# A change to a kernel

A Trainium2 kernel in Tile for eight cores. Each change is traced through the code before it is run; then its result is given, and at the end why.

## The inputs

From the reference program:

~~~python
D_MODEL = 2048
BATCH = 1
SEQ = 256
DEPTH = 2
N_MIXERS = 4
HEAD_DIM = 128
GROUP_WIDTH = D_MODEL // N_MIXERS
MIX_WIDTH = N_MIXERS * GROUP_WIDTH
N_HEADS = GROUP_WIDTH // HEAD_DIM
Q_BLOCK = 128
ROPE_THETA = 10000.0
RMS_EPS = 1e-6
NEG_INF = -1e30
CMP_LEN = 32
CMP_STRIDE = 16
CMP_HIDDEN = HEAD_DIM
SEL_LEN = 64
SEL_TOPN = 16
WINDOW = 512
FORCED_BONUS = 1e6
MLA_Q_RANK = 384
MLA_KV_RANK = 128
MLA_NOPE = 128
MLA_ROPE = 64
MLA_V = 128
IN_WIDTH = sum(width for _, width in IN_SPLITS)
kernel_name = "hybrid_sb_nsa_fox_mla_layer"
_drawn_inputs = setup_float32
def setup_float32(seed: int = 0) -> dict:
    key = jax.random.key(0)
    ks = jax.random.split(key, 17)
    f32 = jnp.float32
    def normal(k, shape, scale):
        return jax.random.normal(k, shape, f32) * scale
    def gain(k, shape):
        return 1.0 + 0.02 * jax.random.normal(k, shape, f32)
    flat = CMP_LEN * HEAD_DIM
    return {
        "x": normal(ks[0], (BATCH, SEQ, D_MODEL), 1.0),
        "pre_norm_g": gain(ks[1], (DEPTH, D_MODEL)),
        "post_norm_g": gain(ks[2], (DEPTH, D_MODEL)),
        "w_in": normal(ks[3], (DEPTH, D_MODEL, IN_WIDTH), D_MODEL ** -0.5),
        "b_in": normal(ks[4], (DEPTH, IN_WIDTH), 0.02),
        "w_out": normal(ks[5], (DEPTH, MIX_WIDTH, D_MODEL), MIX_WIDTH ** -0.5),
        "fox_forget_bias": jax.random.uniform(ks[6], (DEPTH, N_HEADS), f32, 1.0, 4.0),
        "nsa_cmp_pos_k": normal(ks[7], (DEPTH, CMP_LEN, HEAD_DIM), 0.02),
        "nsa_cmp_w1_k": normal(ks[8], (DEPTH, flat, CMP_HIDDEN), flat ** -0.5),
        "nsa_cmp_w2_k": normal(ks[9], (DEPTH, CMP_HIDDEN, HEAD_DIM), CMP_HIDDEN ** -0.5),
        "nsa_cmp_pos_v": normal(ks[10], (DEPTH, CMP_LEN, HEAD_DIM), 0.02),
        "nsa_cmp_w1_v": normal(ks[11], (DEPTH, flat, CMP_HIDDEN), flat ** -0.5),
        "nsa_cmp_w2_v": normal(ks[12], (DEPTH, CMP_HIDDEN, HEAD_DIM), CMP_HIDDEN ** -0.5),
        "mla_q_norm_g": gain(ks[13], (DEPTH, MLA_Q_RANK)),
        "mla_w_uq": normal(ks[14], (DEPTH, MLA_Q_RANK, N_HEADS * (MLA_NOPE + MLA_ROPE)), MLA_Q_RANK ** -0.5),
        "mla_kv_norm_g": gain(ks[15], (DEPTH, MLA_KV_RANK)),
        "mla_w_ukv": normal(ks[16], (DEPTH, MLA_KV_RANK, N_HEADS * (MLA_NOPE + MLA_V)), MLA_KV_RANK ** -0.5),
    }
def setup_float32(seed=0):
    import zlib
    import numpy as np
    out = dict(_drawn_inputs(seed))
    spreads = {}
    factors = {'nsa_cmp_pos_k': 64.0, 'nsa_cmp_pos_v': 20.152, 'mla_q_norm_g': 8.0, 'mla_kv_norm_g': 8.0}
    for name, (base, spread) in spreads.items():
        noise = np.random.default_rng([zlib.crc32(name.encode()), seed]).standard_normal(out[name].shape)
        drawn = base * np.exp(spread * noise) if base else spread * noise
        out[name] = jnp.asarray(drawn.astype(out[name].dtype))
    for name, factor in factors.items():
        out[name] = (out[name] * factor).astype(out[name].dtype)
    return out
def setup_inputs():
    return {k: jnp.asarray(v).astype(jnp.bfloat16) for k, v in setup_float32(0).items()}
~~~

## The kernel

This version passes the check below. Parts that the changes do not touch are left out, as marked.

~~~python
from contextlib import ExitStack
import numpy as np
from concourse import mybir, bass
BF = mybir.dt.bfloat16
FH = mybir.dt.float16
F32 = mybir.dt.float32
ACTF = mybir.ActivationFunctionType
ALU = mybir.AluOpType
AX = mybir.AxisListType
ET = mybir.EngineType
D = 2048
S = 256
EPS = 1e-6
NEG = -1e30
SCALE = 128 ** -0.5
MSCALE = 192 ** -0.5
def input_shard_spec():
    return {"w_out": (None, None, ("core_a", "core_b", "hbm"))}
def _consts():
    import ml_dtypes
    i = np.arange(128)
    ident = np.eye(128)
# ... lines 23 to 69 left out
def kernel(tc, ins, outs):
    with tc.manual_schedule():
        _body(tc, ins, outs)
GROUP = [list(range(8))]
CW = 1152
SEG = [(0, 128), (128, 384)]
def _body(tc, ins, outs):
# ... lines 77 to 86 left out
    P = es.enter_context(tc.sbuf_pool(name="pers", bufs=1))
    W = es.enter_context(tc.sbuf_pool(name="work", bufs=1))
    PS = es.enter_context(tc.psum_pool(name="ps", bufs=1))
    T, V, A, G, Y = nc.tensor, nc.vector, nc.scalar, nc.gpsimd, nc.sync
# ... lines 91 to 93 left out
    ident = P.tile([128, 128], BF, name="ident")
    growA = P.tile([32, 128], BF, name="growA")
    xn_t = P.tile([128, 4160], BF, name="xn", tag="xn")
# ... lines 97 to 100 left out
    wsrc = P.tile([128, 512], BF, name="wsrc")
# ... lines 102 to 112 left out
    def bounded(e, lo, hi):
        return nc.s_assert_within(e, lo, hi, skip_runtime_bounds_check_because="a closed form of the core index, all 8 values listed")
    oF = bounded(a_ * 1536 + b_ * 3852 + a_ * b_ * 4 + p_ * 256 - a_ * b_ * p_ * 256 + 512, 512, 5904)
    Wt = [P.tile([128, 16, CW], BF, name="Wt")] * 2
    wout = [P.tile([128, 16, 256], BF, name=f"wout{l}") for l in range(2)]
    brow = [P.tile([128, CW], BF, name=f"brow{l}") for l in range(2)]
    fbrow = [P.tile([128, 2], BF, name=f"fbrow{l}") for l in range(2)]
    SYNC = mybir.DependencyInfo(mybir.DependencyClass.Sync, mybir.DependencyReason.DATA)
    def wload(l, c0, n, off, parts=2, eng=None, after=None, depth=0):
        kk = 16 // parts
        for q in range(parts):
            src = w_in[l, q * kk * 128:(q + 1) * kk * 128, bass.ds(off, n)].rearrange("(k p) c -> p k c", p=128)
            i = (eng or Y).dma_start(out=Wt[l][:, q * kk:(q + 1) * kk, c0:c0 + n], in_=src)
            dep(i, after)
            if depth and len(chain) >= depth:
                dep(i, chain[-depth])
            chain.append(i)
        return i
    chain = []
    def dep(i, after):
        if after is not None:
            tc.add_manual_dep(i.ins, after.ins.name, SYNC, reason="keep the DMA queues short")
    wload(0, 0, 256, oF)
    growB = P.tile([12, 128], BF, name="growB")
# ... lines 137 to 141 left out
    consts = P.tile([128, 384], BF, name="consts")
    trigt = P.tile([128, 4, 256], FH, name="trigt")
    ctabt = P.tile([128, 2, 16], F32, name="ctabt")
    identh = P.tile([128, 128], FH, name="identh")
    identf = P.tile([128, 128], F32, name="identf")
    onesf = P.tile([128, 128], F32, name="onesf")
    G.memset(onesf[:], 1.0)
    ones = P.tile([128, 128], BF, name="ones")
    G.memset(ones[:], 1.0)
    epsc = P.tile([128, 1], F32, name="epsc")
    G.memset(epsc[:], EPS)
    gcolA = P.tile([128, 32], F32, name="gcolA")
    gcolB = P.tile([128, 12], F32, name="gcolB")
    xown = P.tile([128, 2, 256], BF, name="xown")
    pgrow = P.tile([128, 256], BF, name="pgrow")
    xg = [P.tile([128, 16, 256], FH, name=f"xg{l}") for l in range(2)]
    ssq = [P.tile([128, 2], F32, name=f"ssq{l}") for l in range(2)]
    rbc = P.tile([128, 256], F32, name="rbc")
    rcol = P.tile([128, 2], F32, name="rcol")
    scol = P.tile([128, 2], F32, name="scol")
    lnms = P.tile([128, 2], F32, name="lnms")
    std = P.tile([128, 256], FH, name="std")
    kc = [P.tile([128, 16], FH, name=f"kc{l}") for l in range(2)]
    kcall = [P.tile([128, 8, 16], FH, name=f"kcall{l}") for l in range(2)]
    mix = [P.tile([128, 2, 256], FH, name=f"mix{l}") for l in range(2)]
    mixalls = [[P.tile([128, 8, 256], FH, name=f"mixall{l}{a}") for a in range(2)] for l in range(2)]
    x1all = P.tile([128, 8, 512], FH, name="x1all")
    yb = P.tile([128, 2, 256], FH, name="yb")
    yo = P.tile([128, 2, 256], FH, name="yo")
    sto = P.tile([128, 4], F32, name="sto")
    sta = P.tile([128, 2], F32, name="sta")
    staall = P.tile([128, 8, 2], F32, name="staall")
    x1own = P.tile([128, 2, 256], FH, name="x1own")
    vnat = P.tile([128, 2, 256], FH, name="vnat")
    sg = P.tile([128, 2, 256], FH, name="sg")
    rs = P.tile([128, 2], F32, name="rs")
    st = P.tile([128, 3, 2], F32, name="st")
    yall = [P.tile([128, 8, 256], FH, name=f"yall{j}") for j in range(2)]
    stall = P.tile([128, 8, 4], F32, name="stall")
    aux = [P.tile([128, 4096], BF, name="aux")] * 2
    aux2 = [P.tile([128, 128], BF, name=f"aux2{l}") for l in range(2)]
    prow = P.tile([32, 128], BF, name="prow")
    def bcast_rows(col, name):
        ps = PS.tile([128, 256], F32, name=name, tag="z", bufs=3)
        for b in range(2):
            dg = W.tile([128, 128], F32, name="dg", tag="dg", bufs=2)
            V.tensor_scalar(dg[:], identf[:], col[:, b:b + 1], None, ALU.mult)
            mm(ps[:, b * 128:(b + 1) * 128], onesf[:], dg[:], start=True, stop=True)
        return ps
    def rsq_col(dst, src):
        act(dst, src, ACTF.Ln, bias=epsc[:], scale=1.0 / D)
        act(dst, dst, ACTF.Exp, scale=-0.5)
    def rcp1(t):
        act(t, t, ACTF.Ln, bias=1.0)
        act(t, t, ACTF.Exp, scale=-1.0)
    def rstd_cols(l):
        act(lnms[:], ssq[l][:], ACTF.Ln, bias=epsc[:], scale=1.0 / D)
        act(rcol[:], lnms[:], ACTF.Exp, scale=-0.5)
        act(scol[:], lnms[:], ACTF.Exp, scale=0.5)
    def rstd_mm():
        ps = bcast_rows(rcol, "msbc")
        ps2 = PS.tile([1, 256], F32, name="stdp", tag="z", bufs=3)
        for b in range(2):
            mm(ps2[:, b * 128:(b + 1) * 128], scol[:, b:b + 1], identf[:], start=True, stop=True)
        return ps, ps2
    def rstd_rows(pp=None):
        ps, ps2 = pp or rstd_mm()
        V.tensor_copy(rbc[:], ps[:])
        V.tensor_copy(std[0:1, :], ps2[:])
# ... lines 211 to 214 left out
    def warm(n):
        ps = PS.tile([128, 512], F32, name="warm", tag="z", bufs=3)
        for i in range(n):
            mm(ps[:], wsrc[:, 0:128], wsrc[:], start=True, stop=True)
    warm(8)
    def layer(l, arm, cc):
        kcsem = cc.sems[l]
        w = Wt[l]
        C = lambda k: consts[:, co[arm][k][0]:co[arm][k][0] + co[arm][k][1]]
        class Grp:
            def __init__(self, cols, joint=True, tag="ip"):
                self.ps = PS.tile([128, 2, 256], F32, name="ip", tag=tag, bufs=(2 if tag == "ip" else 1))
                self.cols, self.joint, self.open = cols, joint, set()
            def mains(self, u, k0=0, k1=16, src=None):
                c, g = self.cols[u], 0 if self.joint else u
                for k in range(k0, k1):
                    mm(self.ps[:, u, :], w[:, k, c:c + 128], (xg[l] if src is None else src)[:, k, :], start=g not in self.open, stop=False)
                    self.open.add(g)
            def bias(self, u, stop):
                c = self.cols[u]
                mm(self.ps[:, u, :], brow[l][:, c:c + 128], std[:], start=False, stop=stop)
            def finish(self):
                for u in range(len(self.cols)):
                    self.bias(u, u == len(self.cols) - 1)
            def evac(self, dst, u0=0, n=2, scale=None):
                rb = rbc[:].unsqueeze(1).to_broadcast([128, n, 256])
                if scale is None:
                    V.tensor_tensor(dst, self.ps[:, u0:u0 + n, :], rb, ALU.mult)
                else:
                    V.scalar_tensor_tensor(dst, self.ps[:, u0:u0 + n, :], scale, rb, ALU.mult, ALU.mult)
        class VGrp:
            def __init__(self, pieces, nb=False):
                self.nb, self.ps, self.pc, o = nb, [None, None], [], 0
                for c, n in pieces:
                    self.pc.append((c, n, o))
                    o += n
                self.n = o
                if o > 256:
                    self.sb = W.tile([128, 2, o - 256], F32, name="smb", tag="smb")
            def mains(self, b, k0=0, k1=16, src=None):
                start = self.ps[b] is None
                if start:
                    self.ps[b] = PS.tile([128, 512], F32, name="ip", **(dict(tag="o", bufs=1) if self.nb and b else dict(tag="ip", bufs=2)))
                for k in range(k0, k1):
                    for c, n, o in self.pc:
                        mm(self.ps[b][:, o:o + n], (xg[l] if src is None else src)[:, k, b * 128:(b + 1) * 128], w[:, k, c:c + n], start=start, stop=False)
                        start = False
            def finish(self, b):
                s1, ps, n = std[:, b * 128:(b + 1) * 128], self.ps[b], self.n
                if self.nb:
                    mm(ps[:, 256:258], s1, fbrow[l][:], start=False, stop=False)
                for c, m, o in self.pc:
                    mm(ps[:, o:o + m], s1, brow[l][:, c:c + m], start=False, stop=(o + m == n))
                if n > 256:
                    V.tensor_scalar(self.sb[:, b, :], ps[:, 256:n], rcol[:, b:b + 1], None, ALU.mult)
                act(vnat[:, b, :], ps[:, 0:256], ACTF.Copy, scale=rcol[:, b:b + 1])
        class Gate:
            def __init__(self, c):
                self.c, self.g = c, [None, None]
                self.gu = W.tile([128, 2, 256], FH, name="gu", tag="gu")
            def mm(self, u, k0=0, k1=16):
                if k0 == 0:
                    self.g[u] = Grp((self.c + 128 * u,))
                self.g[u].mains(0, k0, k1)
                if k1 == 16:
                    self.g[u].finish()
            def ev(self, u):
                self.g[u].evac(self.gu[:, u:u + 1, :], 0, 1, scale=None if arm == 0 else 0.5)
            def unit(self, u):
                self.mm(u)
                self.ev(u)
            def sig(self, u):
                e = W.tile([128, 256], F32, name="ge", tag="ge", bufs=2)
                if arm == 0:
                    act(e[:], self.gu[:, u, :], ACTF.Exp, scale=-1.0)
                    rcp1(e[:])
                else:
                    act(e[:], self.gu[:, u, :], ACTF.Tanh)
                return e
            def mul(self, u, e):
                if arm == 0:
                    V.tensor_tensor(sg[:, u, :], self.gu[:, u, :], e[:], ALU.mult)
                else:
                    V.scalar_tensor_tensor(sg[:, u, :], e[:], 1.0, self.gu[:, u, :], ALU.add, ALU.mult)
            def silu(self, u):
                self.mul(u, self.sig(u))
        def x_phase(g, third):
            def use(k0, k1, src=None):
                for k in range(k0, k1):
                    g.mains(0, k, k + 1, src)
                    g.mains(1, k, k + 1, src)
                    if l == 1:
                        third(k, k + 1, src)
            if l == 0:
                V.tensor_copy(identh[:], ident[:])
                pst = PS.tile([128, 32], BF, name="tg", tag="t", bufs=2)
                T.transpose(pst[:], growA[:], ident[0:32, 0:32])
                V.tensor_copy(gcolA[:], pst[:])
                ssp = W.tile([128, 2, 2], F32, name="ssp", tag="ssp")
                junk = W.tile([128, 2, 1024], BF, name="junk", tag="b4a")
                def stats(b, h):
                    xs = xn[:, b, h * 1024:(h + 1) * 1024]
                    if b:
                        act(junk[:, b, :], xs, ACTF.Square, accum_out=ssp[:, b, h:h + 1])
                    else:
                        V.scalar_tensor_tensor(junk[:, b, :], xs, 1.0, xs, ALU.mult, ALU.mult, accum_out=ssp[:, b, h:h + 1])
                xT = xTs[0] = W.tile([128, 16, 256], BF, name="xT", tag="yt")
                for k2 in range(8):
                    pst = PS.tile([128, 2, 256], BF, name="tx", **(dict(tag="z", bufs=3) if k2 % 2 else dict(tag="t", bufs=2)))
# ... lines 324 to 327 left out
                    ks = slice(2 * k2, 2 * k2 + 2)
                    act(xT[:, ks, :], pst[:], ACTF.Copy)
                    for k in range(2 * k2, 2 * k2 + 2):
                        V.tensor_scalar(xg[0][:, k, :], xT[:, k, :], gcolA[:, k:k + 1], None, ALU.mult)
                    if k2 < 4:
                        warm(1)
# ... lines 334 to 345 left out
                pst = PS.tile([128, 32], BF, name="tg", tag="t", bufs=2)
                T.transpose(pst[:, 0:12], growB[:], ident[0:12, 0:12])
                V.tensor_copy(gcolB[:], pst[:, 0:12])
            else:
# ... lines 350 to 359 left out
                ps = PS.tile([128, 256], F32, name="rsbc", tag="z", bufs=3)
                for b in range(2):
                    dg = W.tile([128, 128], FH, name="dgh", tag="dgh", bufs=2)
# ... lines 363 to 365 left out
                rsb = W.tile([128, 256], FH, name="rsb", tag="rsb")
                V.tensor_copy(rsb[:], ps[:])
                sa = W.tile([128, 2], F32, name="sa", tag="sa")
                yt = W.tile([128, 16, 256], FH, name="yt", tag="yt")
                ytv = yt[:].rearrange("p (r j) t -> p r j t", j=2)
                for j in range(2):
                    cc.wait_inc(cc.sems[6 + j], 16, acquire=[yall[j][:]])
                cc.wait_inc(cc.sems[8], 16, acquire=[stall[:]])
                for i, (r0, n) in enumerate(((0, 1), (1, 1), (2, 2), (4, 2), (6, 2))):
                    for j in range(2):
                        V.tensor_tensor(ytv[:, r0:r0 + n, j, :], yall[j][:, r0:r0 + n, :], rsb[:].unsqueeze(1).to_broadcast([128, n, 256]), ALU.mult)
                    if i == 4:
                        pp = rstd_mm()
                    use(2 * r0, 2 * (r0 + n), yt)
                    if i == 1:
                        V.reduce_sum(st[:, 1:3, :].rearrange("p s b -> p (s b)"), stall[:].rearrange("p r f -> p f r"), axis=AX.X)
                        V.tensor_tensor(sa[:], st[:, 2, :], rs[:], ALU.mult)
                        V.scalar_tensor_tensor(sa[:], st[:, 1, :], 2.0, sa[:], ALU.mult, ALU.add)
# ... lines 384 to 387 left out
                for q in range(4):
                    if q == 2:
                        rstd_rows(pp)
                    V.tensor_tensor(xg[1][:, 4 * q:4 * q + 4, :], yt[:, 4 * q:4 * q + 4, :], xg[1][:, 4 * q:4 * q + 4, :], ALU.add)
        def send_x1():
            if l == 1:
                pst = PS.tile([128, 512], FH, name="tyo", tag="t", bufs=2)
                for b in range(2):
                    for j in range(2):
                        T.transpose(pst[:, b * 256 + j * 128:b * 256 + j * 128 + 128], yo[:, j, b * 128:(b + 1) * 128], identh[:])
                for b in range(2):
                    V.scalar_tensor_tensor(x1own[:, b, :], pst[:, b * 256:(b + 1) * 256], rs[:, b:b + 1], xown[:, b, :], ALU.mult, ALU.add)
                cc.remote_dma_broadcast_einops(x1all[:], x1own[:].rearrange("p b c -> p (b c)"), remote_sem=cc.sems[9], repeat="R p f -> S p R f")
        def next_x():
            if l == 0:
                for k in range(16):
                    G.tensor_scalar(xg[1][:, k, :], xTs[0][:, k, :], gcolA[:, 16 + k:17 + k], None, ALU.mult)
        def brows(pieces):
            for c, n, off in pieces:
                (G if l else Y).dma_start(out=brow[l][0:1, c:c + n], in_=b_in[l:l + 1, bass.ds(off, n)])
        def ld_out(l, after=None):
            for q in range(2):
                i = Y.dma_start(out=wout[l][:, q * 8:(q + 1) * 8, :], in_=w_out[l, q * 1024:(q + 1) * 1024, :].rearrange("(k p) c -> p k c", p=128))
                dep(i, after)
        def ld_misc():
            G.dma_start(out=xown[:], in_=x[0, :, bass.ds(pid * 256, 256)].rearrange("(b p) c -> p b c", p=128))
            G.dma_start(out=pgrow[:], in_=post[1:2, bass.ds(pid * 256, 256)].to_broadcast([128, 256]))
        def pv(o, wt, v0, v1, first, last):
            mm(o, v0, wt[:, 0:256], start=first, stop=False)
            mm(o[:, 128:256], v1, wt[:, 256:384], start=False, stop=last)
        def zqk(q, k, more=None, klo=None, tag="z", bufs=3):
            ps = PS.tile([128, 384], F32, name="zq", tag=tag, bufs=bufs)
# ... lines 420 to 430 left out
        def smax(ps, sm=None):
            nm = W.tile([128, 2], F32, name="nm", tag="nm", bufs=4)
            if sm is None:
                sm = W.tile([128, 2], F32, name="sm2", tag="sm2", bufs=4)[:]
            pr = W.tile([128, 384], FH, name="pr", tag="pr", bufs=4)
            for i, (s0, s1) in enumerate(SEG):
                V.reduce_max(nm[:, i:i + 1], ps[:, s0:s1], axis=AX.X, negate=True)
            for i, (s0, s1) in enumerate(SEG):
                act(pr[:, s0:s1], ps[:, s0:s1], ACTF.Exp, bias=nm[:, i:i + 1], accum_out=sm[:, i:i + 1])
            return pr, sm
        def norm(pr, sm):
            V.reciprocal(sm, sm)
            for i, (s0, s1) in enumerate(SEG):
                V.tensor_scalar(pr[:, s0:s1], pr[:, s0:s1], sm[:, i:i + 1], None, ALU.mult)
        def ptrans(pr, on_act=False):
            pst = PS.tile([128, 384], FH, name="tp", tag="t", bufs=2)
            for c in range(3):
                T.transpose(pst[:, c * 128:(c + 1) * 128], pr[:, c * 128:(c + 1) * 128], identh[:])
            wt = W.tile([128, 384], FH, name="pT", tag="pT", bufs=4)
            if on_act:
                act(wt[:], pst[:], ACTF.Copy)
            else:
                V.tensor_copy(wt[:], pst[:])
            return wt
        VN = lambda b, a: vnat[:, b, a * 128:(a + 1) * 128]
        send_kc = lambda: cc.remote_dma_broadcast_einops(kcall[l][:], kc[l][:], remote_sem=kcsem, repeat="R p f -> S p R f")
        got_kc = lambda: cc.wait_inc(kcsem, 16, acquire=[kcall[l][:]])
        def no_kc():
            G.memset(kc[l][:], 0.0)
            send_kc()
        def heads_out(ws, gt, os=None):
            for a in range(2):
                o = PS.tile([128, 256], F32, name="o", tag="z", bufs=3) if os is None else os[a]
                ws(a, o)
                V.tensor_tensor(mix[l][:, a, :], o[:], sg[:, a, :], ALU.mult)
                cc.remote_dma_broadcast_einops(mixalls[l][a][:], mix[l][:, a, :], remote_sem=cc.sems[2 + 2 * l + a], repeat="R p f -> S p R f")
        def sb_arm():
            if l == 0:
# ... lines 469 to 487 left out
                def lt():
                    wload(1, 896, 256, p_ * 256 + 1536, after=gates[1])
                    wload(1, 640, 256, p_ * 256 + 1024, after=gates[1])
                    ld_out(1, gates[1])
# ... lines 492 to 495 left out
            kk = W.tile([128, 2, 256], FH, name="kk", tag="kk")
            ct = W.tile([128, 1, 256], FH, name="ct", tag="ct")
# ... lines 498 to 502 left out
            pst = PS.tile([128, 32], BF, name="tpos", tag="t", bufs=2)
            T.transpose(pst[:], prow[:], ident[0:32, 0:32])
            posT = W.tile([128, 32], BF, name="posT", tag="posT")
            V.tensor_copy(posT[:], pst[:])
            w2r = W.tile([128, 128], BF, name="w2r", tag="w2r")
            V.tensor_scalar(w2r[:, 0:64], aux2[l][:, 64:128], -1.0, None, ALU.mult)
            V.tensor_copy(w2r[:, 64:128], aux2[l][:, 0:64])
            blk = W.tile([128, 32, 15], FH, name="blk", tag="blk")
# ... lines 511 to 517 left out
            qs = W.tile([128, 2, 256], FH, name="qs", tag="qs")
            g2.evac(qs[:], scale=SCALE)
            psc = PS.tile([128, 64], F32, name="psc", tag="o", bufs=1)
            for t in range(32):
                mm(psc[:, 0:15], w1[:, t, :], blk[:, t, :], start=(t == 0), stop=(t == 31))
            ce = W.tile([128, 15], F32, name="ce", tag="ce")
            act(ce[:], psc[:, 0:15], ACTF.Exp, scale=-1.0)
            rcp1(ce[:])
            ch = W.tile([128, 15], FH, name="ch", tag="ch")
# ... lines 527 to 529 left out
            for a in range(2):
                ps = PS.tile([128, 384], F32, name="zt", tag="z", bufs=3)
# ... lines 532 to 536 left out
            for a in range(2):
                nz = W.tile([128, 384], F32, name="nz", tag="nz", bufs=2)
# ... lines 539 to 544 left out
            c1 = W.tile([128, 15], F32, name="c1", tag="c1")
            c2 = W.tile([128, 15], F32, name="c2", tag="c2")
# ... lines 547 to 554 left out
            for a in range(2):
                act(nzs[a][:], nzs[a][:], ACTF.Exp, scale=-1.0)
            for a in range(2):
                act(nzs[a][:], nzs[a][:], ACTF.Ln, bias=1.0)
                sp = W.tile([128, 384], FH, name="sp", tag="sp", bufs=2)
# ... lines 560 to 564 left out
            for a in range(2):
# ... lines 566 to 570 left out
                wt = W.tile([128, 384], FH, name="w", tag="pT", bufs=4)
# ... lines 572 to 583 left out
        def fox_arm():
# ... lines 585 to 598 left out
                def lt():
                    wload(1, 256, 256, p_ * 256 + 3852, after=gates[1])
                    wload(1, 776, 256, p_ * 256 + 5392, after=gates[1])
                    ld_out(1, gates[1])
# ... lines 603 to 608 left out
            kk = W.tile([128, 2, 256], FH, name="kk", tag="kk")
# ... lines 610 to 616 left out
            fa = W.tile([128, 2, 2], F32, name="fa", tag="fa")
            act(fa[:], fv, ACTF.Abs)
            act(fa[:], fa[:], ACTF.Exp, scale=-1.0)
            act(fa[:], fa[:], ACTF.Ln, bias=1.0)
            tanh_set()
            fm = W.tile([128, 2, 2], F32, name="fm", tag="fm")
            V.tensor_scalar(fm[:], fv, -1.0, 0.0, ALU.mult, ALU.max)
            V.tensor_tensor(fm[:], fm[:], fa[:], ALU.add)
            nb = W.tile([128, 2, 2, 128], FH, name="nb", tag="nb")
# ... lines 626 to 632 left out
            qs = W.tile([128, 2, 256], FH, name="qs", tag="qs")
            g2.evac(qs[:], scale=SCALE)
            gt = Gate(776)
            gt.unit(0)
# ... lines 637 to 639 left out
                def more(ps):
                    ut = C("ut")
                    mm(ps[:, 0:128], nb[:, 0, a, :], ut[:, 0:128], start=False, stop=False)
                    mm(ps[:, 128:384], nb[:, 0, a, :], ut, start=False, stop=False)
                    mm(ps[:, 256:384], nb[:, 1, a, :], ut[:, 0:128], start=False, stop=False)
# ... lines 645 to 652 left out
        def tail(gt, prs):
            norm(*prs[0])
            norm(*prs[1])
            gt.ev(1)
            ws = [ptrans(prs[0][0]), ptrans(prs[1][0])]
            gt.mul(1, gt.sig(1))
            heads_out(lambda a, o: pv(o, ws[a], VN(0, a), VN(1, a), True, True), gt)
        def mla_arm():
# ... lines 661 to 665 left out
            def ld_up(after=None):
                dep(Y.dma_start(out=wuq, in_=ins["mla_w_uq"][l, :, bass.ds(p_ * 384, 384)].rearrange("(k p) c -> p k c", p=128)), after)
                dep(Y.dma_start(out=wukv, in_=ins["mla_w_ukv"][l, :, bass.ds(p_ * 512, 512)]), after)
# ... lines 669 to 677 left out
                def lt():
                    wload(1, 640, 256, p_ * 256 + 6480, after=gates[1])
                    ld_out(1, gates[1])
# ... lines 681 to 684 left out
            wr = W.tile([128, 3, 2, 2, 64], BF, name="wr", tag="wr")
# ... lines 686 to 692 left out
            Uq = W.tile([128, 4, 256], F32, name="Uq", tag="b4a")
            sq = W.tile([128, 4, 256], FH, name="sq", tag="b2a")
# ... lines 695 to 702 left out
            psr = PS.tile([128, 2, 256], F32, name="mr", tag="z", bufs=3)
            for k in range(3):
                mm(psr[:, 0, :], ones[:], sq[:, k, :], start=(k == 0), stop=(k == 2))
            rq = W.tile([128, 2, 256], F32, name="rq", tag="rq")
            act(rq[:, 0, :], psr[:, 0, :], ACTF.Ln, bias=epsc[:], scale=1.0 / 384)
            act(rq[:, 0, :], rq[:, 0, :], ACTF.Exp, scale=-0.5)
            g2b.mains(0, 10, 16)
            g2b.bias(0, True)
# ... lines 711 to 714 left out
            mm(psr[:, 1, :], ones[:], sq[:, 3, :], start=True, stop=True)
            act(rq[:, 1, :], psr[:, 1, :], ACTF.Ln, bias=epsc[:], scale=1.0 / 128)
            act(rq[:, 1, :], rq[:, 1, :], ACTF.Exp, scale=-0.5)
            g3.mains(0, 8, 16)
            g3.finish()
            cn = W.tile([128, 4, 256], FH, name="cn", tag="cn")
            cnl = W.tile([128, 4, 256], FH, name="cnl", tag="b4b")
            hl = l == 0
            gi = [4 + 3 * l, 5 + 3 * l, 6 + 3 * l, 10 + l]
            for ks in ((0, 1, 2), (3,)):
                for k in ks:
                    V.scalar_tensor_tensor((Uq if hl else cn)[:, k, :], Uq[:, k, :], gcolB[:, gi[k]:gi[k] + 1], rq[:, k // 3, :], ALU.mult, ALU.mult)
                    if hl:
                        act(cn[:, k, :], Uq[:, k, :], ACTF.Copy)
                if hl:
                    for k in ks:
                        V.tensor_tensor(cnl[:, k, :], Uq[:, k, :], cn[:, k, :], ALU.subtract)
            tanh_set()
            QK = [(cn, k) for k in range(3)] + [(cnl, k) for k in range(3) if hl]
            KK = [cn] + ([cnl] if hl else [])
            kro = W.tile([128, 1, 256], FH, name="kro", tag="kro")
            g3.evac(kro[:], 0, 1)
            ps = PS.tile([128, 2, 256], F32, name="mqr", tag="z", bufs=3)
# ... lines 738 to 740 left out
            qr = W.tile([128, 256], FH, name="qr", tag="qr")
            t1 = W.tile([128, 2, 256], F32, name="t1", tag="t1", bufs=2)
            def rope2(hi, ps, tr):
                V.tensor_tensor(t1[:], ps[:], tr, ALU.mult)
                V.tensor_tensor(hi[:], t1[:, 0, :], t1[:, 1, :], ALU.add)
            rope2(qr, ps, trigt[:, 2:4, :])
            ps = PS.tile([128, 2, 256], F32, name="mq", tag="z", bufs=3)
# ... lines 748 to 750 left out
            qn = W.tile([128, 2, 256], FH, name="qn", tag="qn")
            qnl = W.tile([128, 2, 256], FH, name="qnl", tag="qnl")
            act(qn[:], ps[:], ACTF.Copy, scale=MSCALE)
            if hl:
                V.scalar_tensor_tensor(qnl[:], ps[:], MSCALE, qn[:], ALU.mult, ALU.subtract)
            ps = PS.tile([128, 2, 256], F32, name="mk", tag="z", bufs=3)
# ... lines 757 to 759 left out
            kn = W.tile([128, 2, 256], FH, name="kn", tag="kn")
            knl = W.tile([128, 2, 256], FH, name="knl", tag="knl")
            act(kn[:], ps[:], ACTF.Copy)
            V.tensor_tensor(knl[:], ps[:], kn[:], ALU.subtract)
            ps = PS.tile([128, 2, 256], F32, name="mkr", tag="t", bufs=2)
            for t, name in enumerate(("dup2", "rot2")):
                mm(ps[:, t, :], C(name), kro[:, 0, :], start=True, stop=True)
            kr = W.tile([128, 256], FH, name="kr", tag="kr")
            t1 = W.tile([128, 2, 256], F32, name="t1", tag="t1", bufs=2)
            rope2(kr, ps, trigt[:, 0:2, :])
            ps = PS.tile([128, 2, 256], F32, name="mv", tag="t", bufs=2)
            wvv = wukv.rearrange("p (a t c) -> p a t c", a=2, t=2)[:, :, 1, :]
            for b in range(2):
                mm(ps[:, b, :].rearrange("p (a c) -> p a c", a=2), cn[:, 3, b * 128:(b + 1) * 128], wvv, start=True, stop=True)
            act(vnat[:], ps[:], ACTF.Copy)
            send_x1()
            gt = Gate(640)
            gt.unit(0)
            e0 = gt.sig(0)
            prs = []
            for a in range(2):
                def more(ps):
                    h = slice(64 * a, 64 * a + 64)
                    mm(ps[:, 0:128], qr[h, 0:128], kr[h, 0:128], start=False, stop=False)
                    mm(ps[:, 128:384], qr[h, 128:256], kr[h, 0:256], start=False, stop=False)
                    if hl:
                        mm(ps[:, 0:128], qnl[:, a, 0:128], kn[:, a, 0:128], start=False, stop=False)
                        mm(ps[:, 128:384], qnl[:, a, 128:256], kn[:, a, 0:256], start=False, stop=False)
                prs.append(smax(zqk(qn[:, a, :], kn[:, a, :], more, knl[:, a, :])))
            gt.mm(1)
            gt.mul(0, e0)
            got_kc()
            if l == 0:
                wload(1, 0, 256, 5904, depth=2)
                wload(1, 256, 384, 6160, depth=2)
            tail(gt, prs)
        def nsa_arm():
            if l == 0:
                wload(0, 256, 524, 2816, parts=4)
            brows([(0, 256, p_ * 256 + 2048), (256, 524, 2816), (780, 256, p_ * 256 + 3340)])
            if l == 0:
                Y.dma_start(out=consts[:], in_=bigd[1, :, :])
                Y.dma_start(out=trigt[:], in_=trigd[0, :, :, :])
                wload(0, 780, 256, p_ * 256 + 3340)
                ld_out(0)
                ld_misc()
            else:
                wload(1, 518, 262, 3078, after=gates[0])
                def lt():
                    wload(1, 780, 256, p_ * 256 + 3340, after=gates[1])
                    ld_out(1, gates[1])
                late[0] = lt
            no_kc()
            g1 = Grp((0, 128))
            g2 = Grp((256, 512))
            x_phase(g1, lambda k0, k1, src: g2.mains(0, k0, k1, src))
            next_x()
            tanh_set()
            qq = W.tile([128, 2, 256], FH, name="qq", tag="qq")
            g1.finish()
            g1.evac(qq[:])
            g2.mains(1, 0, 10)
            rt = W.tile([128, 4, 256], FH, name="rt", tag="b2a")
            def rope(dst, src, ti):
                ps = PS.tile([128, 2, 256], F32, name="rp", tag="z", bufs=3)
                for i in range(2):
                    mm(ps[:, i, :], C("rot"), src[:, i, :], start=True, stop=True)
                t1 = W.tile([128, 2, 256], FH, name="nt1", tag="nt1")
                t2 = W.tile([128, 2, 256], FH, name="nt2", tag="nt2")
                V.tensor_tensor(t1[:], src[:], trigt[:, ti:ti + 1, :].to_broadcast([128, 2, 256]), ALU.mult)
                V.tensor_tensor(t2[:], ps[:], trigt[:, ti + 1:ti + 2, :].to_broadcast([128, 2, 256]), ALU.mult)
                V.tensor_tensor(dst, t1[:], t2[:], ALU.add)
            rope(rt[:, 0:2, :], qq, 2)
            g2.mains(1, 10, 16)
            g2.finish()
            kk = W.tile([128, 2, 256], FH, name="kk", tag="kk")
            g2.evac(kk[:])
            vg = VGrp([(384, 128), (640, 140)])
            vg.mains(0, 0, 6)
            rope(rt[:, 2:4, :], kk, 0)
            vg.mains(0, 6, 16)
            vg.finish(0)
            sums = W.tile([128, 2, 2, 2], F32, name="sums", tag="sums")
            prs = [[None, None], [None, None]]
            for a in range(2):
                prs[0][a] = smax(zqk(rt[:, a, :], rt[:, 2, :]), sums[:, 0, a, :])
            vg.mains(1)
            vg.finish(1)
            send_x1()
            be = W.tile([128, 2, 12], F32, name="be", tag="be")
            act(be[:], vg.sb[:], ACTF.Tanh, scale=0.5)
            bg = W.tile([128, 3, 2, 2], F32, name="bg", tag="bg")
            V.tensor_scalar(be[:, :, 0:6], be[:, :, 0:6], pcol[:, 0:1], None, ALU.mult)
            V.scalar_tensor_tensor(be[:, :, 0:6], be[:, :, 6:12], pcol[:, 1:2], be[:, :, 0:6], ALU.mult, ALU.add)
            V.tensor_scalar(bg[:], be[:, :, 0:6].rearrange("p b (h t) -> p t h b", t=3), 0.5, 0.5, ALU.mult, ALU.add)
            zw = [zqk(rt[:, a, :], rt[:, 3, :], **({} if a == 0 else dict(tag="o", bufs=1))) for a in range(2)]
            def norms(t):
                V.reciprocal(sums[:, t, :, :], sums[:, t, :, :])
                V.tensor_tensor(sums[:, t, :, :], sums[:, t, :, :], bg[:, t + 1, :, :], ALU.mult)
                for a in range(2):
                    pr = prs[t][a][0]
                    for i, (s0, s1) in enumerate(SEG):
                        V.tensor_scalar(pr[:, s0:s1], pr[:, s0:s1], sums[:, t, a, i:i + 1], None, ALU.mult)
            norms(0)
            for a in range(2):
                prs[1][a] = smax(zw[a], sums[:, 1, a, :])
            gt = Gate(780)
            gt.mm(0)
            ws = [[None, None], [None, None]]
            ws[0][0] = ptrans(prs[0][0][0])
            ws[1][0] = ptrans(prs[0][1][0], True)
            bgr = W.tile([128, 2, 2], F32, name="bgr", tag="bgr")
            V.tensor_tensor(bgr[:], bg[:, 0, :, :], C("rv").unsqueeze(1).to_broadcast([128, 2, 2]), ALU.mult)
            gt.mm(1, 0, 8 if l else 16)
            gt.ev(0)
            e0 = gt.sig(0)
            if l == 0:
                norms(1)
            os = [PS.tile([128, 256], F32, name="o", tag="z", bufs=3) for a in range(2)]
            got_kc()
            pst = PS.tile([128, 128], FH, name="tvc", tag="t", bufs=2)
            T.transpose(pst[0:16, :], kcall[l][:, 1, :], identh[:])
            vc = W.tile([16, 128], FH, name="vc", tag="vc")
            psc = PS.tile([128, 2, 2, 16], F32, name="zc", tag="z", bufs=3)
            for a in range(2):
                for b in range(2):
                    mm(psc[:, a, b, :], rt[:, a, b * 128:(b + 1) * 128], kcall[l][:, 0, :], start=True, stop=False)
                    mm(psc[:, a, b, :], ident[:], C("mcmp")[:, b * 16:b * 16 + 16], start=False, stop=True)
            if l == 0:
                gt.ev(1)
            cm = W.tile([128, 2, 2], F32, name="cm", tag="cm")
            V.reduce_max(cm[:], psc[:], axis=AX.X)
            cz = W.tile([128, 2, 2, 16], F32, name="cz", tag="cz")
            V.tensor_tensor(cz[:], psc[:], cm[:].unsqueeze(3).to_broadcast([128, 2, 2, 16]), ALU.subtract)
            act(vc[:], pst[0:16, :], ACTF.Copy)
            act(cz[:], cz[:], ACTF.Exp)
            if l == 1:
                norms(1)
                gt.mm(1, 8, 16)
            gt.mul(0, e0)
            ws[0][1] = ptrans(prs[1][0][0], True)
            ws[1][1] = ptrans(prs[1][1][0], True)
            cs = W.tile([128, 2, 2], F32, name="cs", tag="cs")
            V.reduce_sum(cs[:], cz[:], axis=AX.X)
            V.reciprocal(cs[:], cs[:])
            V.tensor_tensor(cs[:], cs[:], bgr[:], ALU.mult)
            cp = W.tile([128, 2, 2, 16], FH, name="cp", tag="cp")
            V.tensor_tensor(cp[:], cz[:], cs[:].unsqueeze(3).to_broadcast([128, 2, 2, 16]), ALU.mult)
            for a in range(2):
                pv(os[a], ws[a][0], VN(0, 0), VN(1, 0), True, False)
            pst = PS.tile([128, 512], FH, name="tcp", tag="t", bufs=2)
            for a in range(2):
                for b in range(2):
                    T.transpose(pst[0:16, a * 256 + b * 128:a * 256 + b * 128 + 128], cp[:, a, b, :], identh[:])
            if l == 1:
                gt.ev(1)
            cpT = W.tile([16, 512], FH, name="cpT", tag="cpT")
            V.tensor_copy(cpT[:], pst[0:16, :])
            for a in range(2):
                pv(os[a], ws[a][1], VN(0, 1), VN(1, 1), False, False)
            gt.mul(1, gt.sig(1))
            def heads(a, o):
                mm(o, vc[:], cpT[:, a * 256:(a + 1) * 256], start=False, stop=True)
            if l == 0:
                wload(1, 0, 256, p_ * 256 + 2048, depth=2)
                wload(1, 256, 262, 2816, depth=2)
            heads_out(heads, gt, os)
        (sb_arm, nsa_arm, fox_arm, mla_arm)[arm]()
        if arm and l == 1:
            ln_set()
    pcol = P.tile([128, 2], F32, name="pcol")
    pcd = nc.inline_tensor(np.tile(np.array([[[1.0, 0.0]], [[0.0, 1.0]]], np.float32), (1, 128, 1)), name="pcd")
    G.dma_start(out=pcol[:], in_=pcd[bass.ds(p_, 1), :, :].rearrange("a p t -> (a p) t"))
    gates, xTs, rest, late = [None, None], [None], [None], [None]
    def out_proj0(cc):
        pst = PS.tile([128, 512], BF, name="txo", tag="t", bufs=2)
        for j in range(2):
            for b in range(2):
                T.transpose(pst[:, j * 256 + b * 128:j * 256 + b * 128 + 128], xown[:, b, j * 128:(j + 1) * 128], ident[:])
        xT_own = W.tile([128, 2, 256], BF, name="xT_own", tag="xto")
        V.tensor_copy(xT_own[:].rearrange("p j t -> p (j t)"), pst[:])
        prod = W.tile([128, 2, 3, 256], BF, name="prod", tag="b4b")
        pss = PS.tile([128, 3, 2], F32, name="pss", tag="o", bufs=1)
        psy = [PS.tile([128, 256], F32, name=f"psy{j}", tag="ip", bufs=2) for j in range(2)]
        def stat(s):
            for b in range(2):
                for j in range(2):
                    mm(pss[:, s, b:b + 1], prod[:, j, s, b * 128:(b + 1) * 128], ones[:, 0:1], start=(j == 0), stop=(j == 1))
        for a in range(2):
            cc.wait_inc(cc.sems[2 + a], 16, acquire=[mixalls[0][a][:]])
            for j in range(2):
                for r in range(8):
                    i = mm(psy[j][:], wout[0][:, 2 * r + a, j * 128:(j + 1) * 128], mixalls[0][a][:, r, :], start=(a == r == 0), stop=(a == 1 and r == 7))
                    if a == j == r == 0:
                        gates[0] = i
        for j in range(2):
            gp = gcolB[:, j:j + 1]
            if j == 1:
                act(prod[:, j, 0, :], psy[j][:], ACTF.Square)
                stat(0)
                V.tensor_copy(sta[:], pss[:, 0, :])
                cc.remote_dma_broadcast_einops(staall[:], sta[:], remote_sem=cc.sems[10], repeat="R p f -> S p R f")
            V.tensor_scalar(yo[:, j, :], psy[j][:], gp, None, ALU.mult)
            V.tensor_scalar(yb[:, j, :], yo[:, j, :], gcolB[:, 2 + j:3 + j], None, ALU.mult)
            cc.remote_dma_broadcast_einops(yall[j][:], yb[:, j, :], remote_sem=cc.sems[6 + j], repeat="R p f -> S p R f")
            if j == 0:
                act(prod[:, j, 0, :], psy[j][:], ACTF.Square)
            V.tensor_tensor(prod[:, j, 1, :], yo[:, j, :], xT_own[:, j, :], ALU.mult)
            V.tensor_tensor(prod[:, j, 2, :], yo[:, j, :], yo[:, j, :], ALU.mult)
        def more():
            stat(1)
            stat(2)
            V.tensor_copy(sto[:], pss[:, 1:3, :].rearrange("p s b -> p (s b)"))
            cc.remote_dma_broadcast_einops(stall[:], sto[:], remote_sem=cc.sems[8], repeat="R p f -> S p R f")
            cc.wait_inc(cc.sems[10], 16, acquire=[staall[:]])
            gates[1] = V.reduce_sum(st[:, 0, :], staall[:].rearrange("p r f -> p f r"), axis=AX.X)
        rest[0] = more
    yall2 = xg[0][:].rearrange("p (b r) c -> p b r c", b=2)
    yb2 = [P.tile([128, 256], FH, name=f"yb2{b}") for b in range(2)]
    q2 = [P.tile([128, 1], F32, name=f"q2{b}") for b in range(2)]
    qall2 = [P.tile([128, 8, 1], F32, name=f"qall2{b}") for b in range(2)]
    def out_proj1(cc):
        psy2 = [PS.tile([128, 256], F32, name=f"psy2{b}", tag="ip", bufs=2) for b in range(2)]
        for a in range(2):
            cc.wait_inc(cc.sems[4 + a], 16, acquire=[mixalls[1][a][:]])
            for b in range(2):
                for r in range(8):
                    mm(psy2[b][:], mixalls[1][a][:, r, b * 128:(b + 1) * 128], wout[1][:, 2 * r + a, :], start=(a == r == 0), stop=(a == 1 and r == 7))
        for b in range(2):
            ps = psy2[b]
            junk = W.tile([128, 256], BF, name="jk", tag="jk")
            act(junk[:], ps[:], ACTF.Square, accum_out=q2[b][:])
            cc.remote_dma_broadcast_einops(qall2[b][:], q2[b][:], remote_sem=cc.sems[13 + b], repeat="R p f -> S p R f")
            V.tensor_tensor(yb2[b][:], ps[:], pgrow[:], ALU.mult)
            cc.remote_dma_broadcast_einops(yall2[:, b, :, :], yb2[b][:], remote_sem=cc.sems[11 + b], repeat="R p f -> S p R f")
        cc.wait_inc(cc.sems[9], 16, acquire=[x1all[:]])
        for b in range(2):
            cc.wait_inc(cc.sems[13 + b], 16, acquire=[qall2[b][:]])
            cc.wait_inc(cc.sems[11 + b], 16, acquire=[yall2[:, b, :, :]])
    shared = [yall2, qall2[0][:], qall2[1][:], kcall[0][:], kcall[1][:], *[mixalls[l][a][:] for l in range(2) for a in range(2)], yall[0][:], yall[1][:], staall[:], stall[:], x1all[:]]
    with tc.collective(replica_groups=GROUP, shared_outs=shared, sems=15) as cc:
        cc.wait_entry_barrier(synchronizes=shared)
        for arm in tc.Switch(m_, 4):
            chain.clear()
            layer(0, arm, cc)
            warm((14, 9, 26, 8)[arm])
            out_proj0(cc)
            layer(1, arm, cc)
            warm((7, 8, 18, 7)[arm])
            out_proj1(cc)
    s2 = P.tile([128, 2], F32, name="s2")
    tt = [W.tile([128, 8, 256], FH, name=f"ota{b}", tag=("yt" if b else "ota")) for b in range(2)]
    ots = [W.tile([128, 8, 256], BF, name=f"ot{b}", tag=("b4a" if b else "b4b")) for b in range(2)]
    def scales(b):
        V.reduce_sum(s2[:, b:b + 1], qall2[b][:].rearrange("p r f -> p f r"), axis=AX.X)
        rsq_col(s2[:, b:b + 1], s2[:, b:b + 1])
    def scale(b):
        act(tt[b][:, 4:8, :], yall2[:, b, 4:8, :], ACTF.Copy, scale=s2[:, b:b + 1])
        V.tensor_scalar(tt[b][:, 0:4, :], yall2[:, b, 0:4, :], s2[:, b:b + 1], None, ALU.mult)
    def put(b, r0, n, q):
        r = slice(r0, r0 + n)
        V.tensor_tensor(ots[b][:, r, :], tt[b][:, r, :], x1all[:, r, b * 256:(b + 1) * 256], ALU.add)
        q.dma_start(out=out[0, b * 128:(b + 1) * 128, 256 * r0:256 * (r0 + n)], in_=ots[b][:, r, :].rearrange("p r c -> p (r c)"))
    scales(0)
    scale(0)
    scales(1)
    put(0, 0, 4, Y)
    put(0, 4, 4, Y)
    scale(1)
    put(1, 0, 4, Y)
    put(1, 4, 2, A)
    put(1, 6, 2, Y)
    es.close()
~~~

## The check

Each version is built for the chip and then run in the instruction-level simulator with its race detector on. The run must end, and the outputs must be finite and agree with the reference within bounds. A version can fail by a data race, a semaphore race, a deadlock, NaN or inf, wrong values, a read of memory that it has not written, or a refusal by the build. The simulator fills memory that was never written with NaN and refuses most reads of bytes that still belong to an earlier tile. Tile gives a tile its slot at its first write; tiles of one tag take their slots in the order in which the code first writes them, while other ready work may be reordered; a deadlock over slots is found when the kernel is built.

## Change 1, to the kernel above

~~~diff
--- before.py
+++ after.py
@@ -974,7 +974,7 @@
             cc.wait_inc(cc.sems[10], 16, acquire=[staall[:]])
             gates[1] = V.reduce_sum(st[:, 0, :], staall[:].rearrange("p r f -> p f r"), axis=AX.X)
         rest[0] = more
-    yall2 = xg[0][:].rearrange("p (b r) c -> p b r c", b=2)
+    yall2 = P.tile([128, 2, 8, 256], FH, name="yall2")
     yb2 = [P.tile([128, 256], FH, name=f"yb2{b}") for b in range(2)]
     q2 = [P.tile([128, 1], F32, name=f"q2{b}") for b in range(2)]
     qall2 = [P.tile([128, 8, 1], F32, name=f"qall2{b}") for b in range(2)]
@@ -996,7 +996,7 @@
         for b in range(2):
             cc.wait_inc(cc.sems[13 + b], 16, acquire=[qall2[b][:]])
             cc.wait_inc(cc.sems[11 + b], 16, acquire=[yall2[:, b, :, :]])
-    shared = [yall2, qall2[0][:], qall2[1][:], kcall[0][:], kcall[1][:], *[mixalls[l][a][:] for l in range(2) for a in range(2)], yall[0][:], yall[1][:], staall[:], stall[:], x1all[:]]
+    shared = [yall2[:], qall2[0][:], qall2[1][:], kcall[0][:], kcall[1][:], *[mixalls[l][a][:] for l in range(2) for a in range(2)], yall[0][:], yall[1][:], staall[:], stall[:], x1all[:]]
     with tc.collective(replica_groups=GROUP, shared_outs=shared, sems=15) as cc:
         cc.wait_entry_barrier(synchronizes=shared)
         for arm in tc.Switch(m_, 4):
~~~

### Trace

1. The diff by hunk.
 - Hunk 1: `yall2` stops being a rearranged view of `xg[0]` and becomes its own tile of pool `pers` (`bufs=1`), `[128, 2, 8, 256]` FH.
 - Hunk 2: `shared` lists `yall2[:]` in place of `yall2`. No semaphore, PSUM bank or loop is altered.

2. Hunk 1, shape and users. The old view split 16 rows into `(b r)` with b=2 and r=8, which gives `[128, 2, 8, 256]` FH. The new tile has the same shape and dtype. The users are `yall2[:, b, :, :]` as broadcast destination and in `cc.wait_inc`, and `yall2[:, b, 4:8, :]` and `yall2[:, b, 0:4, :]` in `scale`. Indexing a tile yields an access pattern, as `yall[j][:, r0:r0 + n, :]` does elsewhere. All indices are in range: b is 0 or 1, and r runs 0 to 7.

3. Who writes the bytes before the first read? For b=0, each core sends `yb2[0]`, `[128, 256]`, with `cc.sems[11]`. `cc.wait_inc(cc.sems[11 + b], 16, acquire=[yall2[:, b, :, :]])` precedes `scale(0)`. For b=1 the semaphore is 12. The eight sections of 256 columns fill `yall2[:, b]` completely, so no unwritten byte is read.

4. Does losing the alias remove an ordering that was needed? `xg[0]` is written in layer 0's `x_phase` and read by layer 0's matmuls. With separate bytes, a remote arrival in `yall2` cannot strike those reads. The separation only removes hazards. The `scale` operands are in SBUF on ScalarE and VectorE, which is legal.

5. Hunk 2: every other entry of `shared` is an access pattern, and `yall2[:]` is one as well. The entry barrier `cc.wait_entry_barrier(synchronizes=shared)` therefore covers the new tile.

6. Space. The new tile takes 2 * 8 * 256 * 2 = 8192 bytes per partition, where the view took none. Does it fit? The Trainium skill (SBUF page) gives 224 KiB active less 16 KiB of descriptor scratch, about 208 KiB = 212992 bytes. Small tiles are rounded up to 32 bytes.

7. Pool `pers`, printed tiles without the new one.
 - ident, growA, xn, wsrc: 256+256+8320+1024 = 9856.
 - Wt 36864 (one tile listed twice), wout 16384, brow 4608, fbrow 64: running 67776.
 - growB 256, consts 768, trigt 2048, ctabt 128, identh 256, identf 512, onesf 512, ones 256, epsc 32, gcolA 128, gcolB 64: 72736.
 - xown 1024, pgrow 512, xg 16384, ssq 64, rbc 1024, three columns 96, std 512: 92352.
 - kc 64, kcall 512, mix 2048, mixalls 16384, x1all 8192: 119552.
 - yb, yo 2048, sto, sta, staall 128, x1own, vnat, sg 3072, rs, st 64: 124864.
 - yall 8192, stall 128, aux 8192, aux2 512, prow 256, yb2 1024, q2, qall2 128, pcol, s2 64: 143360.

8. Pool `work`, one slot set per tag at its largest tile.
 - dg 1024, smb 96, gu 1024, ge 2048, ssp 32, b4a 4096, yt 8192, dgh 512, rsb 512, sa 32: 17568.
 - nm, sm2 256, pr 3072, pT 3072, kk 1024, ct 512, posT 64, w2r 256, blk 960, qs 1024, ce, ch 96: 27904.
 - nz 3072, c1, c2 128, sp 1536, fa, fm 64, nb 1024, wr 1536, b2a 2048, rq 2048, cn 2048, b4b 4096: 45504.
 - kro, qr 1024, t1 4096, qn, qnl, kn, knl 4096, kr 512, qq 1024, nt1, nt2 2048: 58304.
 - sums, be, bg, bgr 224, vc 256, cm, cz, cs, cp 448, cpT 1024, xto 1024, jk 512, ota 4096: 65888.

9. The printed total before the change is 143360 + 65888 = 209248 bytes, 3744 under 212992. That agrees with a version that builds and leaves little for tiles in the lines left out, which can only add. After the change it is 217440 bytes, 4448 over. Rounding cannot explain 4448 bytes: the tiles padded to 32 gain only a few hundred bytes in total.

10. Could slots of different arms overlap and save the space? Both pools are opened once before `tc.Switch` and closed by `es.close()`, so each tag holds its slots throughout. The `pers` tiles stay allocated and the new one has its own name, so it shares no slot. One reservation remains: the skill gives the usable size as approximate. Against the full 224 KiB = 229376 bytes the total would fit, but the kernel issues DMAs on `G`, whose descriptor rings occupy that scratch.

11. Weighing: the data flow of the change is sound, with the arrivals closed by the waits on `cc.sems[11 + b]`. The fault met first is allocation, before any instruction runs: 8192 new bytes against at most 3744 free. The forecast is a refusal by the build for lack of SBUF space.

Verdict before the run: the build refuses it (chance of passing: 12 in 100).

### Result

The version was refused by the build.

~~~text
ValueError: Not enough space for pool "work" with 64.34375 kb per partition, max_allocated=0 in MemoryType.SB. There was 59.84375 kb per partition left
Pool allocated at kernel.py:101
~~~

## Trying a fix

Step 9 found this fault. `work` asks for 64.34375 kb, its 65888 bytes; 59.84375 kb, or 61280 bytes, is left beside `pers`, which now holds `yall2`. A repair must free 4608 bytes: `ota` gives 4096 and `xto` 1024, since both can use slots whose data is dead by then.

~~~diff
--- before.py
+++ after.py
@@ -937,5 +937,5 @@
             for b in range(2):
                 T.transpose(pst[:, j * 256 + b * 128:j * 256 + b * 128 + 128], xown[:, b, j * 128:(j + 1) * 128], ident[:])
-        xT_own = W.tile([128, 2, 256], BF, name="xT_own", tag="xto")
+        xT_own = W.tile([128, 2, 256], BF, name="xT_own", tag="gu")
         V.tensor_copy(xT_own[:].rearrange("p j t -> p (j t)"), pst[:])
         prod = W.tile([128, 2, 3, 256], BF, name="prod", tag="b4b")
@@ -1009,5 +1009,6 @@
             out_proj1(cc)
     s2 = P.tile([128, 2], F32, name="s2")
-    tt = [W.tile([128, 8, 256], FH, name=f"ota{b}", tag=("yt" if b else "ota")) for b in range(2)]
+    ota = W.tile([128, 2, 8, 256], FH, name="ota", tag="yt")
+    tt = [ota[:, b, :, :] for b in range(2)]
     ots = [W.tile([128, 8, 256], BF, name=f"ot{b}", tag=("b4a" if b else "b4b")) for b in range(2)]
     def scales(b):
~~~

The pool `work` falls by 5120 bytes to 60768, 512 below the 61280 left. `ota` fills the 8192-byte slot of `yt`, whose layer 1 reads precede the join, and `xT_own` follows the gate's last read of `gu`. Both halves of `ota` are written before they are read. The new risks are the shared slots' release order across the arms and a fault that the refusal hid; both look small, as `yt` is already reused after the join. Chance of passing: 90 in 100.

The patched version passed the check.

The run confirms that the pools now fit and that this version passes; it was not run on a chip. The patch cures the shortage and keeps `yall2` apart from `xg[0]`. Given up are the separate slots of `ota` and `xT_own`, whose first writes now wait for the last uses in `yt` and `gu`. Putting `jk` on the tag `rsb` instead of moving `xT_own` would free exactly enough, untested.

## Why change 1 failed

The rule that decides comes from the message: a pool's whole need must fit in what the open pools leave per partition. The Trainium skill's SBUF page gives about 208 KiB usable. Before the change these lines were safe because `yall2` was a rearranged view of `xg[0]`, which added no storage.

On a chip. The build refuses this version, so no program exists and nothing reaches a chip.

The trace in hindsight. The forecast was right. Steps 6 to 9 decided it, by adding up both pools against 212992 bytes. The printed `pers` tiles come to 151552 with the new one; 212992 less the 61280 left is 151712, so 160 bytes more are taken. Step 9's overrun of 4448 was counted from 212992; the message's shortage is 4608, and step 11's "at most 3744 free" held, the spare being 3584. The doubt in step 10, whether the full 224 KiB might count, is settled: the message's figure fits the reduced limit. The patched version passed, so the shortage hid no second fault that the check finds.

To carry over. When a change replaces a view of an existing tile by a tile of its own, add its bytes per partition to the totals of all open pools and compare with the usable SBUF.
